# A change to a kernel

A Trainium2 kernel in raw Bass for eight cores. Each change is traced through the code before it is run; then its result is given, and at the end why.

## The inputs

From the reference program:

~~~python
D_MODEL = 1024
BATCH = 8
SEQ = 2048
DEPTH = 1
DEC_BATCH = 128
DEC_SEQ = 1
PAST_LEN = 16384
D_MIX = D_MODEL
D_RET = D_MIX // 2
D_LRU = D_MIX - D_RET
N_RET_HEADS = 4
RET_HEAD_DIM = D_RET // N_RET_HEADS
N_LRU_BLOCKS = 8
LRU_BLOCK = D_LRU // N_LRU_BLOCKS
CONV_LRU = 4
CONV_FFN = 3
D_FF = ((8 * D_MODEL // 3 + 127) // 128) * 128
CHUNK = 128
ROPE_BASE = 10000.0
LRU_C = 8.0
EPS = 1e-6
N_MOD = 6
D_PROJ = 4 * D_RET + 2 * D_LRU
def setup_inputs(seed: int = 0) -> dict:
    key = jax.random.key(seed)
    ks = jax.random.split(key, 40)
    f32 = jnp.float32
    nrm = lambda k, shape, s: jax.random.normal(k, shape, f32) * s
    L = DEPTH
    u = jax.random.uniform(ks[20], (L, D_LRU), f32, 0.9, 0.999)
    sa = u ** (1.0 / LRU_C)
    lam = jnp.log(sa) - jnp.log1p(-sa)
    return {
        "x_prompt": nrm(ks[0], (BATCH, SEQ, D_MODEL), 1.0),
        "x_sample": nrm(ks[1], (DEC_BATCH, DEC_SEQ, D_MODEL), 1.0),
        "c_prompt": nrm(ks[2], (BATCH, D_MODEL), 1.0),
        "c_sample": nrm(ks[3], (DEC_BATCH, D_MODEL), 1.0),
        "state_ret": nrm(ks[4], (L, DEC_BATCH, N_RET_HEADS, RET_HEAD_DIM, RET_HEAD_DIM), 0.5),
        "state_lru_h": nrm(ks[5], (L, DEC_BATCH, D_LRU), 0.5),
        "state_lru_conv": nrm(ks[6], (L, DEC_BATCH, CONV_LRU - 1, D_LRU), 1.0),
        "state_ffn_conv": nrm(ks[7], (L, DEC_BATCH, CONV_FFN - 1, D_FF), 1.0),
        "w_ada": nrm(ks[8], (L, D_MODEL, N_MOD * D_MODEL), 0.3 * D_MODEL ** -0.5),
        "b_ada": nrm(ks[9], (L, N_MOD * D_MODEL), 0.02),
        "g_mix": 1.0 + nrm(ks[10], (L, D_MODEL), 0.02),
        "w_in": nrm(ks[11], (L, D_MODEL, D_PROJ), D_MODEL ** -0.5),
        "conv_lru_w": nrm(ks[12], (L, CONV_LRU, D_LRU), CONV_LRU ** -0.5),
        "conv_lru_b": nrm(ks[13], (L, D_LRU), 0.02),
        "w_r": nrm(ks[14], (L, N_LRU_BLOCKS, LRU_BLOCK, LRU_BLOCK), LRU_BLOCK ** -0.5),
        "b_r": nrm(ks[15], (L, D_LRU), 0.02),
        "w_i": nrm(ks[16], (L, N_LRU_BLOCKS, LRU_BLOCK, LRU_BLOCK), LRU_BLOCK ** -0.5),
        "b_i": nrm(ks[17], (L, D_LRU), 0.02),
        "lam": lam,
        "w_out": nrm(ks[18], (L, D_MIX, D_MODEL), D_MIX ** -0.5),
        "g_ffn": 1.0 + nrm(ks[19], (L, D_MODEL), 0.02),
        "w_up_conv": nrm(ks[21], (L, D_MODEL, D_FF), D_MODEL ** -0.5),
        "w_up_gate": nrm(ks[22], (L, D_MODEL, D_FF), D_MODEL ** -0.5),
        "conv_ffn_w": nrm(ks[23], (L, CONV_FFN, D_FF), CONV_FFN ** -0.5),
        "conv_ffn_b": nrm(ks[24], (L, D_FF), 0.02),
        "w_down": nrm(ks[25], (L, D_FF, D_MODEL), D_FF ** -0.5),
        "g_final": 1.0 + nrm(ks[26], (D_MODEL,), 0.02),
    }
~~~

## The kernel

This version passes the check below. Parts that the changes do not touch are left out, as marked.

~~~python
import math
from contextlib import ExitStack
import numpy as np
import concourse.bass as bass
import concourse.mybir as mybir
from concourse.bass_utils import run_bass_kernel_spmd
F32 = mybir.dt.float32
BF16 = mybir.dt.bfloat16
AF = mybir.ActivationFunctionType
ALU = mybir.AluOpType
AX = mybir.AxisListType
D = 1024
# ... lines 13 to 17 left out
NT = 16
# ... lines 19 to 22 left out
def _consts():
# ... lines 24 to 31 left out
    cos = np.cos(ang).astype(np.float32).astype(np.float64)
    sin = np.sin(ang).astype(np.float32).astype(np.float64)
    log_g = np.log(1.0 - 2.0 ** (-5.0 - np.arange(4, dtype=np.float64)))
    inner = (np.arange(SEQ) % 512 + 1.0)[:, None]
    dec = np.concatenate([np.exp(inner * log_g[None, :]), (128.0 ** -0.5) * np.exp(-inner * log_g[None, :])], axis=1)
    tab = np.stack([dec[:, :, None] * cos[:, None, :], dec[:, :, None] * sin[:, None, :]], axis=1)
    c["rope"] = np.ascontiguousarray(tab.astype(np.float32))
    c["g512"] = [float(np.exp(512.0 * log_g[h])) for h in range(4)]
    c["g1"] = [float(np.exp(log_g[h])) for h in range(4)]
    angS = (np.float32(PAST_LEN) * inv_freq).astype(np.float32)
    cs = np.cos(angS).astype(np.float32)
    sn = np.sin(angS).astype(np.float32)
    sc = np.float32(128.0 ** -0.5)
    c["rotS"] = np.stack([cs, sn, cs * sc, sn * sc]).astype(np.float32)
    return c
CONST = _consts()
VFM = {}
_off = 0
for _n, _w in [("g_mix", 8), ("g_ffn", 8), ("g_fin", 8), ("clw", 16), ("clb", 4), ("b_r", 4), ("b_i", 4), ("lam", 4),
               ("cfw", 66), ("cfb", 22), ("b_ada", 48)]:
    VFM[_n] = (_off, _w)
    _off += _w
NVFM = _off
class Tick:
    def __init__(self, sem):
        self.sem = sem
        self.n = 0
    def __call__(self, inst):
        inst.then_inc(self.sem, 1)
        self.n += 1
        return self.n
class Fills:
    def __init__(self):
        self.n = {}
        self.place = {}
    def add(self, bank, *key):
        k = self.n.get(bank, 0)
        self.n[bank] = k + 1
        self.place[(bank,) + key] = k + 1
        return k
    def up(self, bank, *key):
        return self.place[(bank,) + key]
BANKS = ["01", "0", "1", "2", "3", "4", "5", "6", "7"]
# ... lines 75 to 81 stand in the diff
       "scan", "hc", "cat", "xci", "xcb", "bnd", "gsf", "xm"]
    + ["s_sq", "s_rs", "s_h", "s_xl", "s_qk", "s_xc", "s_qT", "s_qm", "s_krbf", "s_tg", "s_th", "s_la", "s_m", "s_hl", "s_vpe",
       "s_osum", "s_vg", "s_prod", "s_pow", "s_ret", "s_x1", "s_sq2", "s_rs2", "s_h2", "s_uc", "s_gl", "s_aT", "s_y", "s_sq3",
       "s_rs3", "s_yo"]
    + ["d_u%d" % k for k in range(6)] + ["d_u0%d" % c for c in range(4)] + ["d_u4%d" % c for c in range(4)] + ["d_dn0", "d_dn1", "d_gfin", "d_scf", "d_cfs", "d_rp", "d_ya0", "d_ya1", "d_xl0", "d_xl1", "d_xl2", "d_xl3", "yadd", "d_yp0", "d_yp1"]
    + ["u_init", "u_gelu", "u_bnd", "ysq", "yrs", "yo"]
)
def declare(nc):
    d = {}
    def din(name, shape):
        d[name] = nc.dram_tensor(name, list(shape), F32, kind="ExternalInput").ap()
    def dout(name, shape):
        d[name] = nc.dram_tensor(name, list(shape), F32, kind="ExternalOutput").ap()
    din("xp", [SEQ, D])
    din("xsT", [128, 8, NS])
    din("cT", [128, 8, 17])
    din("st_ret", [NS, 4, 128, 128])
    din("st_hT", [128, 4, NS])
    din("st_clT", [128, 4, 3, NS])
    din("st_cfT", [128, NFF, 2, NS])
    din("w_ada0", [128, 4, 4096])
    din("w_ada", [32, 128, 1024])
    din("w_in", [128, 6, 4096])
    din("w_out", [D, D])
    din("w_upc", [NFF, 128, 1024])
    din("w_upg", [NFF, 128, 1024])
    din("w_dn", [DFF, D])
    din("wr_bd", [128, 4, 128])
    din("wi_bd", [128, 4, 128])
    din("vfm", [128, NVFM])
    din("row_g_final", [D])
    for n in ["ident", "maskT", "rope", "rotS"]:
        din("c_" + n, CONST[n].shape)
    dout("yp", [SEQ, D])
    dout("ysT", [128, 8, NS])
    dout("o_retp", [4, 128, 128])
    dout("o_hpT", [128, 4])
    dout("o_clpT", [128, 4, 3])
    dout("o_cfpT", [128, NFF, 2])
    dout("o_rets", [NS, 4, 128, 128])
    dout("o_hsT", [128, 4, NS])
# ... lines 123 to 127 left out
def allocate(nc, es):
    B = {}
# ... lines 130 to 135 left out
    def at(off, name, shape, dt=F32):
        n = size[dt]
        for w in shape[1:]:
            n *= w
        off = (off + 31) // 32 * 32
        B[name] = nc.alloc_sbuf_tensor_at("sb_" + name, list(shape), dt, offset=off)
        return off + n
    o = base
    for name, shape, dt in [
        ("ident", [128, 128], F32), ("identb", [128, 128], BF16), ("ones", [128, 128], F32), ("vfm", [128, NVFM], F32),
        ("modT", [128, 6, 8, 17], F32), ("gsm", [128, 8], F32), ("gsf", [128, 8], F32), ("cf", [128, 4], F32),
# ... lines 147 to 152 left out
        ("s_hT", [128, 8, NS], BF16), ("xsT", [128, 8, NS], F32), ("s_sq", [128, 8, NS], F32), ("s_xn", [128, 8, NS], F32),
        ("s_ms", [128, NS], F32), ("s_rs", [128, NS], F32), ("s_x1", [128, 8, NS], F32), ("ucar", [128, NFF, 2], F32),
# ... lines 155 to 197 left out
        at(ht + i * 8192, "hT%d" % i, [128, 8, 512], BF16)
    at(ht + 8192, "wc3", [128, 4, 8, 128], BF16)
    m1 = ht + 16384
    at(m1, "m1", [128, 1024])
    at(m1 + 4096, "tab", [128, 2, 8, 64])
    at(m1, "wg3", [128, 4, 8, 128], BF16)
    rot = m1 + 8192
    for i in range(2):
        at(rot + 2048 * i, "rot%d" % i, [128, 1024], BF16)
        at(rot + 4096 + 2048 * i, "qkT%d" % i, [128, 8, 128], BF16)
        at(rot + 8192 + 4096 * i, "catl%d" % i, [128, 4, 512], BF16)
        at(rot + 20480 + 1024 * i, "v_bf%d" % i, [128, 512], BF16)
    for i in range(4):
        at(rot + 16384 + 1024 * i, "catr%d" % i, [128, 4, 128], BF16)
        at(rot + 4096 * i, "xe%d" % i, [128, D])
    at(rot, "aT", [128, NFF, 512], BF16)
    x1t = rot + 22528
    for i in range(2):
        at(x1t + 4096 * i, "x1t%d" % i, [128, D])
        at(x1t + 4096 * i, "yt%d" % i, [128, D])
    at(x1t, "wada1", [128, 8, 512], BF16)
    p = x1t
    for n, w in [("f_us", 1), ("f_gs", 1), ("f_cs", 2), ("f_uc", 1)]:
        p = at(p, n, [128, NFF, w * NS])
    at(p, "f_aT", [128, NFF, NS], BF16)
    gm = x1t + 8192
    at(gm, "gate_m", [128, D])
    at(gm, "gate_f", [128, D])
    xt = gm + 4096
    at(xt, "xt", [128, D])
    for name, off in [("xl0", xt), ("xl1", xt + 6144), ("xl2", xt + 10240), ("xl3", ht)]:
        at(off, name, [128, D])
    at(xt + 4096, "h", [128, D], BF16)
    at(xt + 6144, "gs_row", [128, D])
    at(xt + 10240, "sh_row", [128, D])
    st = xt + 14336
    at(st, "s_S", [128, 4, 4, 128])
    at(st, "s_tmp", [NS, 512])
    for i in range(4):
        at(st + 2048 + 1024 * i, "s_m%d" % i, [NS, 4, 64])
    at(st + 6144, "s_rot", [NS, 4, 64])
# ... lines 239 to 244 stand in the diff
    at(w0, "wada0", [128, 8, 512], BF16)
    at(w0, "s_vg", [NS, 4, 4, 128], BF16)
    at(w0 + 4096, "s_QM", [128, 4, 4, NS])
    at(w0 + 5120, "s_krbf", [NS, 512], BF16)
    at(w0 + 6144, "s_vbf", [NS, 512], BF16)
    at(w0 + 7168, "s_qT", [128, 4, NS])
    for i in range(2):
        at(w0 + 4096 * i, "xr%d" % (i + 2), [128, D])
    at(w0, "wc5", [128, 2, 8, 128], BF16)
    at(w0 + 4096, "wg5", [128, 2, 8, 128], BF16)
    m2 = w0 + 8192
    at(m2, "m2", [128, 1024])
    for i in range(2):
        at(m2 + 2048 * i, "ac%d" % (i + 1), [128, 512])
    at(m2, "junk", [128, D], BF16)
    at(m2 + 2048, "junk3", [128, D], BF16)
    at(xt, "s_c", [128, 8, 17])
    return B
def V(B, name):
    o, w = VFM[name]
    return B["vfm"][:, o:o + w]
def h4(ap):
    return ap.rearrange("p (h d) -> p h d", h=4)
def cols(i, w=128):
    return slice(i * w, (i + 1) * w)
def over(ap, n):
    return ap.unsqueeze(2).broadcast_to([ap.shape[0], ap.shape[1], n])
def xbuf(B, T):
    return B["xe%d" % T] if T < 4 else B["xt"]
def xsem(S, T):
    return S["d_xe%d" % T] if T < 4 else S["d_xt"]
def xloads(T):
    return 16 if T < 4 else 16 * (T - 3)
def norm_out(B, T):
    return B["hT%d" % ((T // 4) % 2)] if T < NT else B["hT0"]
LAST_BANKS = ["0", "1", "7"]
SQ_AT = [(8, 20), (5, 11), (5, 11)]
SCALE_AT = [(10, 22), (7, 13), (7, 13)]
def out_banks(T):
    if T < 11:
        return ("3", "2")
    n = 2 * (T - 11)
    return LAST_BANKS[n % 3], LAST_BANKS[(n + 1) % 3]
def sp_program(e, G, B, S, F):
    e.dma_start(out=B["s_c"][:], in_=G["cT"]).then_inc(S["d_c"], 16)
    e.dma_start(out=B["vfm"][:], in_=G["vfm"]).then_inc(S["d_vfm"], 16)
    e.dma_start(out=B["ident"][:], in_=G["c_ident"]).then_inc(S["d_ident"], 16)
    for T in range(4):
        e.dma_start(out=xbuf(B, T)[:], in_=G["xp"][cols(T), :]).then_inc(xsem(S, T), 16)
    e.dma_start(out=B["tab"][:], in_=G["c_rope"][cols(0)]).then_inc(S["d_tab"], 16)
    e.wait_ge(S["scT"], 1)
    sp_load_x(e, G, B, S, 4)
    e.dma_start(out=B["maskT"][:], in_=G["c_maskT"]).then_inc(S["d_mask"], 16)
    e.dma_start(out=B["xsT"][:], in_=G["xsT"]).then_inc(S["d_xs"], 16)
    e.dma_start(out=B["s_h0"][:], in_=G["st_hT"]).then_inc(S["d_sst"], 16)
    e.dma_start(out=B["s_cl"][:], in_=G["st_clT"]).then_inc(S["d_sst"], 16)
    e.dma_start(out=B["s_rot"][:], in_=G["c_rotS"].partition_broadcast(NS)).then_inc(S["d_rot"], 16)
    for tau in range(NT):
        sp_slot(e, G, B, S, F, tau)
    sp_tail(e, G, B, S, F)
    sp_ffn(e, G, B, S, F)
    e.wait_ge(S["d_out"], 16 * 3)
    e.wait_ge(S["d_outT"], 16 * 4)
    e.wait_ge(S["d_cfs"], 32)
    e.wait_ge(S["d_rp"], 16)
    e.wait_ge(S["d_So"], 64)
    e.wait_ge(S["d_yp0"], 16 * 8)
    e.wait_ge(S["d_yp1"], 16 * 9)
def sp_load_x(e, G, B, S, T):
    if T >= 5:
        e.wait_ge(S["hh"], T - 4)
    if T < NT:
        src = G["xp"][cols(T), :]
    else:
        t = T - NT
        if t < 12:
            e.wait_ge(S["d_x1st%d" % (t % 2)], 16 * (t // 2 + 1))
        else:
            e.wait_ge(S["d_x1r"], 64)
        src = G["x1_scr"][cols(t), :]
    e.dma_start(out=B["xt"][:], in_=src).then_inc(S["d_xt"], 16)
def sp_store_x1(e, G, B, S, T):
    e.wait_ge(S["d_acc%d" % (T % 2)], 16 * (T // 2 + 1))
    e.dma_start(out=G["x1_scr"][cols(T), :], in_=B["x1t%d" % (T % 2)][:]).then_inc(S["d_x1st%d" % (T % 2)], 16)
def sp_slot(e, G, B, S, F, tau):
    if tau >= 12:
        sp_store_S(e, G, B, S, F, tau - 12)
    if tau + 5 < NT + 4:
        sp_load_x(e, G, B, S, tau + 5)
    if tau == 11:
        e.wait_ge(S["s_prod"], 1)
        sp_load_S(e, G, B, S, 0)
# ... lines 337 to 344 stand in the diff
    if tau == 9:
        e.wait_ge(S["s_xl"], 1)
        e.wait_ge(S["d_sst"], 32)
        e.dma_start(out=G["o_clsT"][:, :, 0:2, :], in_=B["s_cl"][:, :, 1:3, :]).then_inc(S["d_outT"], 16)
        e.dma_start(out=G["o_clsT"][:, :, 2, :], in_=B["s_xl"][:]).then_inc(S["d_outT"], 16)
    if tau == 14:
        e.wait_ge(S["s_hl"], 1)
        e.dma_start(out=G["o_hsT"], in_=B["s_a"][:]).then_inc(S["d_outT"], 16)
def sp_tail(e, G, B, S, F):
    sp_load_x(e, G, B, S, NT + 4)
    e.wait_ge(S["hc"], 16)
    e.dma_start(out=G["o_hpT"], in_=B["hcar"][:]).then_inc(S["d_out"], 16)
    e.dma_start(out=G["o_clpT"], in_=B["xcar"][:]).then_inc(S["d_out"], 16)
    e.wait_ge(S["free7"], F.up("7", "kv", NT - 1))
    e.dma_start(out=G["o_retp"].rearrange("h k v -> k h v"), in_=h4(B["Z"][:, :])).then_inc(S["d_rp"], 16)
    sp_store_x1(e, G, B, S, 10)
    for T in range(12, 16):
        e.wait_ge(S["d_xr%d" % (T - 12)], 16)
        e.dma_start(out=G["x1_scr"][cols(T), :], in_=B["xr%d" % (T - 12)][:]).then_inc(S["d_x1r"], 16)
        if T == 13:
            sp_store_x1(e, G, B, S, 11)
def sp_store_S(e, G, B, S, F, g):
    e.wait_ge(S["free4"], F.up("4", "skv", g, 3))
    e.dma_start(out=G["o_rets"][4 * g:4 * g + 4].rearrange("b h k v -> k b h v"), in_=B["s_S"][:]).then_inc(S["d_So"], 16)
def sp_load_S(e, G, B, S, g):
    e.dma_start(out=B["s_S"][:], in_=G["st_ret"][4 * g:4 * g + 4].rearrange("b h k v -> k b h v")).then_inc(S["d_S"], 16)
def sp_ffn(e, G, B, S, F):
    for s in range(NST):
        if s >= 1:
            sp_store_y(e, G, B, S, 4 * s - 1)
        if s + 1 < NST:
            sp_load_x(e, G, B, S, NT + 4 * s + 5)
        if s == 0:
            sp_sample_ffn(e, G, B, S, F)
            e.wait_ge(S["full7"], F.up("7", "swo"))
            e.wait_ge(S["d_outT"], 16 * 3)
            e.dma_start(out=B["gfin"][:], in_=G["row_g_final"].partition_broadcast(128)).then_inc(S["d_gfin"], 16)
        if s + 1 < NST:
            sp_load_x(e, G, B, S, NT + 4 * s + 6)
            sp_load_x(e, G, B, S, NT + 4 * s + 7)
        if s + 2 < NST:
# ... lines 386 to 417 left out
def pe_program(e, B, S, F):
    e.wait_ge(S["scT"], 1)
    for hb in range(4):
        pe_ada(e, B, S, F, hb)
        if hb == 0:
            e.wait_ge(S["d_ident"], 16)
        if hb < 2:
            e.wait_ge(S["free5"], F.up("5", "ada", hb))
            pe_row(e, B, S, F, "23"[hb], ("sh", hb), hb, lambda k: B["modT"][:, 0, k, 16:17])
# ... lines 427 to 430 left out
    for T in range(4):
        pe_x(e, B, S, F, T)
    for tau in range(NT):
# ... lines 434 to 448 left out
def pe_ada(e, B, S, F, hb):
    w = B["wada%d" % ADA_BUF[hb]]
    e.wait_ge(S["d_w%d" % ADA_BUF[hb]], 16 * ADA_NTH[hb])
    pe_fill(e, S, F, "5", "ada", hb)
# ... lines 453 to 461 left out
def pe_x(e, B, S, F, T):
    if T < 4:
        e.wait_ge(S["h0"], T + 1)
# ... lines 465 to 477 left out
def pe_L1(e, B, S, F, i):
    s, c = divmod(i, 4)
    hT = B["hT%d" % (s % 2)]
    e.wait_ge(S["free5"], F.up("5", "x", 4 * s + 3))
# ... lines 482 to 496 left out
    T = tau
# ... lines 498 to 526 left out
def pe_qk(e, B, S, F, T):
    e.wait_ge(S["free5"], F.up("5", "x", T))
# ... lines 529 to 542 left out
def pe_o_kv(e, B, S, F, T):
# ... lines 544 to 554 left out
    for h in range(4):
        i = e.matmul(B["ps7"][:, cols(h)], B["rot%d" % a][:, cols(4 + h)], B["v_bf%d" % a][:, cols(h)],
# ... lines 557 to 577 left out
def pe_qkT(e, B, S, F, T):
    e.wait_ge(S["rot"], T + 1)
    pe_fill(e, S, F, "6", "qkT", T)
    pb = B["ps6"][:, :].bitcast(BF16)
    for h in range(8):
        i = e.transpose(pb[:, cols(h)], B["rot%d" % (T % 2)][:, cols(h)], B["identb"][:])
# ... lines 584 to 589 left out
def pe_bg(e, B, S, F, tau):
    if tau in ADA_SLOT:
# ... lines 592 to 596 left out
    if tau in (2, 3):
        e.wait_ge(S["free5"], F.up("5", "ada", 2 + tau))
        pe_row(e, B, S, F, "5", ("gm", tau - 2), tau - 2, lambda k: B["modT"][:, 2, k, 16:17])
    if 3 <= tau <= 6:
        j = tau - 3
        e.wait_ge(S["s_h"], 1)
# ... lines 603 to 625 left out
    if tau == 11:
        for half in range(2):
            e.wait_ge(S["free5"], F.up("5", "ada", 6 + half))
            pe_row(e, B, S, F, "5", ("fsh", half), half, lambda k: B["modT"][:, 3, k, 16:17])
        e.wait_ge(S["gsf"], 1)
        for half in range(2):
            pe_row(e, B, S, F, "5", ("fgs", half), half, lambda k: B["gsf"][:, k:k + 1])
# ... lines 633 to 661 left out
def pe_ffn(e, B, S, F):
    for s in range(NST):
        e.wait_ge(S["free5"], F.up("5", "x", NT + 4 * s + 3))
# ... lines 665 to 717 left out
def pe_ffn_bg(e, B, S, F, s, m):
    if (s, m) == (0, 15):
        for half in range(2):
            e.wait_ge(S["free5"], F.up("5", "ada", 10 + half))
            pe_row(e, B, S, F, "5", ("gf", half), half, lambda k: B["modT"][:, 5, k, 16:17])
# ... lines 723 to 761 left out
def act_program(e, B, S, F):
    c = Tick(S["act"])
    e.wait_ge(S["d_c"], 16)
    e.activation(B["scT"][:], B["s_c"][:], AF.Silu).then_inc(S["scT"], 1)
    e.wait_ge(S["d_vfm"], 16)
    n = c(e.activation(B["sp"][:], V(B, "lam"), AF.Exp, scale=-1.0))
    e.wait_ge(S["act"], n)
    e.activation(B["sp"][:], B["sp"][:], AF.Ln, bias=1.0).then_inc(S["sp"], 1)
    e.wait_ge(S["d_ident"], 16)
    e.activation(B["identb"][:], B["ident"][:], AF.Copy).then_inc(S["identb"], 1)
    for T in range(4):
        act_square(e, B, S, F, T, B["he%d" % T][:])
# ... lines 774 to 777 left out
    act_square(e, B, S, F, 4, B["h"][:])
    for T in range(4):
        act_x(e, B, S, F, T)
    e.wait_ge(S["d_xs"], 16)
    e.activation(B["s_sq"][:], B["xsT"][:], AF.Square).then_inc(S["s_sq"], 1)
    for tau in range(NT):
# ... lines 784 to 792 left out
def act_square(e, B, S, F, T, junk):
    e.wait_ge(xsem(S, T), xloads(T))
    if T >= 1:
        e.wait_ge(S["sq"], T)
    if T >= 4:
        e.wait_ge(S["rr"], T - 3)
    e.activation(junk, xbuf(B, T)[:], AF.Square, accum_out=B["ss"][:, T % 4:T % 4 + 1]).then_inc(S["sq"], 1)
def act_x(e, B, S, F, T):
    e.wait_ge(S["full5"], F.up("5", "x", T))
    e.activation(norm_out(B, T)[:, :, cols(T % 4)], B["ps5"][:, :].bitcast(BF16).rearrange("p (k t) -> p k t", k=8), AF.Copy
                 ).then_inc(S["free5"], 1)
def act_gates(e, B, S, F, i):
# ... lines 805 to 808 left out
    e.activation(B["u"][:], B["ps5"][:, :], AF.Tanh, bias=B["hb_r"][:, k:k + 1], scale=0.5).then_inc(S["free5"], 1)
    e.wait_ge(S["full6"], F.up("6", "L2", i))
    e.activation(B["ig"][:], B["ps6"][:, :], AF.Tanh, bias=B["hb_i"][:, k:k + 1], scale=0.5).then_inc(S["free6"], 1)
def act_decay(e, B, S, F, i, c):
    k = i % 4
    u = B["u"]
    e.wait_ge(S["free5"], F.up("5", "L2", i))
    n = c(e.activation(B["aa"][:], u[:], AF.Exp, scale=B["hcf"][:, k:k + 1], bias=B["hcf"][:, k:k + 1]))
    e.wait_ge(S["act"], n)
    n = c(e.activation(u[:], u[:], AF.Exp, scale=B["cf"][:, k:k + 1], bias=B["cf"][:, k:k + 1]))
    e.wait_ge(S["act"], n)
    e.activation(u[:], u[:], AF.Sqrt, scale=-0.25, bias=B["quarter"][:, 0:1]).then_inc(S["sqr"], 1)
def act_L1(e, B, S, F, i):
    k = i % 4
    if i >= 2:
        e.wait_ge(S["cat"], i - 1)
        e.wait_ge(S["hc"], i - 1)
    e.wait_ge(S["full2"], F.up("2", "L1", i))
    o = VFM["clw"][0] + k * 4 + 3
    e.activation(B["xc%d" % (i % 2)][:], B["ps2"][:, :], AF.Identity, scale=B["vfm"][:, o:o + 1],
                 bias=V(B, "clb")[:, k:k + 1]).then_inc(S["xci"], 1)
    e.wait_ge(S["full3"], F.up("3", "L1", i))
    e.activation(B["gl%d" % (i % 2)][:], B["ps3"][:, :], AF.Gelu_apprx_tanh).then_inc(S["free3"], 1)
def act_gn(e, B, S, F, T):
    e.wait_ge(S["rs"], T + 1)
    if T >= 1:
        e.wait_ge(S["ret"], T)
    for h in range(4):
        i = e.activation(B["gn"][:, cols(h)], B["ps4"][:, cols(h)], AF.Identity, scale=B["rs"][:, h:h + 1],
                         bias=B["nb"][:, h:h + 1])
    i.then_inc(S["free4"], 1)
def act_catr(e, B, S, F, T, bank):
    e.wait_ge(S["full" + bank], F.up(bank, "retT", T))
    if T >= 4:
        done = out_banks(T - 4)[1]
        e.wait_ge(S["full" + done], F.up(done, "O", T - 4))
    e.activation(B["catr%d" % (T % 4)][:].rearrange("p a b -> p (a b)"), B["ps" + bank][:, :].bitcast(BF16)[:, 0:512], AF.Copy
                 ).then_inc(S["free" + bank], 1)
def act_slot(e, B, S, F, tau, c):
    T = tau
    if tau >= 1:
        act_gates(e, B, S, F, tau - 1)
        act_decay(e, B, S, F, tau - 1, c)
    if T != 1:
        act_L1(e, B, S, F, T)
    e.wait_ge(S["full6"], F.up("6", "qkT", T))
    e.activation(B["qkT%d" % (T % 2)][:].rearrange("p a b -> p (a b)"), B["ps6"][:, :].bitcast(BF16), AF.Copy
                 ).then_inc(S["free6"], 1)
    if tau >= 1:
# ... lines 858 to 863 stand in the diff
    e.wait_ge(S["full1"], F.up("1", "vg", T))
# ... lines 865 to 871 stand in the diff
    act_bg(e, B, S, F, tau, c)
def act_bg(e, B, S, F, tau, c):
    if tau in (2, 3):
        act_row(e, B, S, F, "5", "gm", tau - 2, B["gate_m"])
    if 3 <= tau <= 6:
        j = tau - 3
        e.wait_ge(S["full5"], F.up("5", "sp", j))
        e.activation(B["s_proj"][:, cols(j, 512)], B["ps5"][0:NS, :], AF.Copy).then_inc(S["free5"], 1)
    if tau == 7:
        e.wait_ge(S["s_xl"], 1)
        e.activation(B["s_gl"][:].rearrange("p a b -> p (a b)"), B["ps5"][:, 4 * NS:8 * NS], AF.Gelu_apprx_tanh
                     ).then_inc(S["free5"], 1)
    if tau == 9:
        e.wait_ge(S["full5"], F.up("5", "ada", 11))
        e.wait_ge(S["s_qk"], 1)
        e.activation(B["s_krbf"][:], B["s_proj"][:, 512:1024], AF.Copy)
        e.activation(B["s_vbf"][:], B["s_proj"][:, 1024:1536], AF.Copy).then_inc(S["s_krbf"], 1)
        e.activation(B["s_tmp"][:], B["s_proj"][:, 1536:2048], AF.Tanh, scale=0.5).then_inc(S["s_tg"], 1)
    if tau == 10:
        e.wait_ge(S["free5"], F.up("5", "sg"))
        n = c(e.activation(B["s_g"][:], B["s_g"][:], AF.Tanh, scale=0.5))
        e.wait_ge(S["act"], n)
        e.activation(B["s_t"][:], B["s_g"][:, 0:4, :], AF.Copy).then_inc(S["s_th"], 1)
    if tau == 12:
        e.wait_ge(S["s_la"], 1)
        e.activation(B["s_a"][:], B["s_t"][:], AF.Exp)
        n = c(e.activation(B["s_m"][:], B["s_t"][:], AF.Exp, scale=2.0))
        e.wait_ge(S["act"], n)
        e.activation(B["s_m"][:], B["s_m"][:], AF.Sqrt, scale=-0.25, bias=B["quarter"][:, 0:1]).then_inc(S["s_m"], 1)
    if tau == 11:
        e.wait_ge(S["hs"], NT)
        e.wait_ge(S["hh"], NT - 4)
        for half in range(2):
            act_row(e, B, S, F, "5", "fsh", half, B["sh_row"])
        for half in range(2):
            act_row(e, B, S, F, "5", "fgs", half, B["gs_row"])
def act_ffn(e, B, S, F, c):
    cfw, cfb = VFM["cfw"][0], VFM["cfb"][0]
    for s in range(NST):
        for m in range(NFF + 1):
# ... lines 912 to 937 left out
            if s + 1 < NST and m in SQ_AT[s]:
                act_square(e, B, S, F, NT + 4 * s + 4 + SQ_AT[s].index(m), B["aT"][:, 20:22, :].rearrange("p a b -> p (a b)"))
            act_ffn_bg(e, B, S, F, s, m)
        e.wait_ge(S["free6"], F.up("6", "g", s, NFF - 1))
        if s + 1 < NST:
# ... lines 943 to 950 left out
            act_square(e, B, S, F, X + 2, B["junk"][:])
            act_x(e, B, S, F, X + 2)
            act_ysq(e, B, S, 4 * s, B["junk3"][:])
            act_square(e, B, S, F, X + 3, B["junk"][:])
# ... lines 955 to 989 left out
def dve_program(e, B, S, F):
# ... lines 991 to 994 left out
    e.tensor_scalar(B["hb_r"][:], V(B, "b_r"), 0.5, None, ALU.mult)
    e.tensor_scalar(B["hb_i"][:], V(B, "b_i"), 0.5, None, ALU.mult)
    for hb in range(4):
        dve_ada(e, B, S, F, hb)
        if hb >= 2:
            k = 4 * (hb - 2)
            e.wait_ge(S["free5"], F.up("5", "ada", hb))
            e.scalar_tensor_tensor(B["gsm"][:, k:k + 4], B["modT"][:, 1, k:k + 4, 16], 1.0, V(B, "g_mix")[:, k:k + 4], ALU.add,
                                   ALU.mult).then_inc(S["gsmh"], 1)
    for T in range(4):
        dve_scale(e, B, S, F, T)
        e.wait_ge(S["free3"], F.up("3", "sh", 1))
        e.wait_ge(S["hs"], T + 1)
        e.tensor_tensor(B["he%d" % T][:], xbuf(B, T)[:], B["sh_row"][:], ALU.add).then_inc(S["h0"], 1)
    for tau in range(NT):
        dve_slot(e, B, S, F, tau, c)
    dve_x1(e, B, S, F, 10, 1)
    dve_ret(e, B, S, F, NT - 2)
    dve_bn(e, B, S, F, NT - 1, c)
    dve_kv(e, B, S, F, NT - 1, c)
    dve_x1(e, B, S, F, 11, 0)
    dve_x1(e, B, S, F, 11, 1)
    dve_fin(e, B, S, F, NT - 1, c)
    dve_ffn(e, B, S, F, c)
def dve_ada(e, B, S, F, hb):
    e.wait_ge(S["full5"], F.up("5", "ada", hb))
    k = 4 * (hb % 2)
    e.tensor_tensor(B["modT"][:, hb // 2, k:k + 4, :], B["ps5"][:, 0:68].rearrange("p (c n) -> p c n", c=4),
                    over(V(B, "b_ada")[:, 4 * hb:4 * hb + 4], 17), ALU.add).then_inc(S["free5"], 1)
def dve_scale(e, B, S, F, T):
    if T == 0:
        e.wait_ge(S["free3"], F.up("3", "gs", 1))
    if T == NT:
        e.wait_ge(S["free5"], F.up("5", "fgs", 1))
    e.wait_ge(S["rr"], T + 1)
    x = xbuf(B, T)
    e.scalar_tensor_tensor(x[:], x[:], B["rstd"][:, T % 4:T % 4 + 1], B["gs_row"][:], ALU.mult, ALU.mult).then_inc(S["hs"], 1)
def dve_fin(e, B, S, F, i, c):
    s, k = divmod(i, 4)
    u, ig, xc = B["u"], B["ig"], B["xc%d" % (i % 2)]
    e.wait_ge(S["sqr"], i + 1)
    e.wait_ge(S["free2"], F.up("2", "L1", i))
    if s == 0:
        c(e.memset(u[:, 0:1], 0.5))
    n = c(e.scalar_tensor_tensor(ig[:], ig[:], 1.0, xc[:], ALU.add, ALU.mult))
    e.wait_ge(S["dve"], n)
    n = c(e.tensor_tensor(ig[:], ig[:], u[:], ALU.mult))
    e.wait_ge(S["xcb"], i + 1)
    e.wait_ge(S["dve"], n)
    init = 0.0 if s == 0 else B["hcar"][:, k:k + 1]
    e.tensor_tensor_scan(xc[:], B["aa"][:], ig[:], init, ALU.mult, ALU.add).then_inc(S["scan"], 1)
    e.wait_ge(S["scan"], i + 1)
# ... lines 1047 to 1059 stand in the diff
    e.wait_ge(S["free01"], F.up("01", "qk", T))
    e.tensor_tensor(B["rot%d" % (T % 2)][:], B["m1"][:], B["m2"][:], ALU.add).then_inc(S["rot"], 1)
def dve_kv(e, B, S, F, T, c):
    s, t = divmod(T, 4)
    sb = B["S_bf%d" % (T % 2)]
    Z = B["Z"]
    e.wait_ge(S["full7"], F.up("7", "kv", T))
    if t < 3:
        if s == 0:
            e.tensor_copy(sb[:], B["ps7"][:, :]).then_inc(S["free7"], 1)
        else:
            e.tensor_tensor(sb[:], B["ps7"][:, :], Z[:], ALU.add).then_inc(S["free7"], 1)
        return
    src = B["ps7"][:, :]
    if s > 0:
        e.wait_ge(S["free7"], F.up("7", "kv", T - 1))
        n = c(e.tensor_tensor(Z[:], src, Z[:], ALU.add))
        e.wait_ge(S["dve"], n)
        src = Z[:]
    for h in range(4):
        i = e.tensor_scalar(Z[:, cols(h)], src[:, cols(h)], CONST["g512"][h], None, ALU.mult)
    if T == NT - 1:
        i.then_inc(S["free7"], 1)
        return
    e.wait_ge(S["dve"], c(i))
    e.tensor_copy(sb[:], Z[:]).then_inc(S["free7"], 1)
def dve_bn(e, B, S, F, T, c):
    e.wait_ge(S["full4"], F.up("4", "o", T))
    if T >= 1:
        e.wait_ge(S["rs"], T)
    for h in range(4):
        i = e.bn_stats(B["stats"][:, h, :], B["ps4"][:, cols(h)])
    e.wait_ge(S["dve"], c(i))
    for h in range(4):
        i = e.bn_aggr(B["mv"][:, h, :], B["stats"][:, h, :])
    e.wait_ge(S["dve"], c(i))
    e.tensor_scalar(B["vpe"][:], B["mv"][:, :, 1], EPS, 4.0, ALU.add, ALU.mult).then_inc(S["rs_in"], 1)
def dve_conv(e, B, S, F, i, c):
    s, k = divmod(i, 4)
    xc = B["xc%d" % (i % 2)]
    e.wait_ge(S["xci"], i + 1)
    if s > 0:
        e.wait_ge(S["bnd"], i - 3)
        n = c(e.tensor_tensor(xc[:, 0:3], xc[:, 0:3], B["bnd"][:, k, :], ALU.add))
        e.wait_ge(S["dve"], n)
    for sh in (1, 2, 3):
        o = VFM["clw"][0] + k * 4 + 3 - sh
        n = c(e.scalar_tensor_tensor(xc[:, sh:512], B["ps2"][:, 0:512 - sh], B["vfm"][:, o:o + 1], xc[:, sh:512], ALU.mult,
                                     ALU.add))
        if sh < 3:
            e.wait_ge(S["dve"], n)
    e.tensor_copy(B["xcar"][:, k, :], B["ps2"][:, 509:512]).then_inc(S["free2"], 1)
def dve_x1(e, B, S, F, T, half):
    a = T % 2
    bank = out_banks(T)[half]
    e.wait_ge(S["full" + bank], F.up(bank, "O", T))
    if half == 0:
        if T == 0:
            e.wait_ge(S["free5"], F.up("5", "gm", 1))
            e.wait_ge(S["full5"], F.up("5", "ada", 8))
        elif T >= 2:
            e.wait_ge(S["d_x1st%d" % a], 16 * (T // 2))
    e.tensor_tensor(B["x1t%d" % a][:, cols(half, 512)], B["ps" + bank][:, :], B["gate_m"][:, cols(half, 512)], ALU.mult
                    ).then_inc(S["free" + bank], 1)
def dve_x1_last(e, B, S, F, T):
    if T == 12:
        e.wait_ge(S["d_So"], 64)
    for half, bank in enumerate(out_banks(T)):
        e.wait_ge(S["full" + bank], F.up(bank, "O", T))
        e.tensor_tensor(B["xr%d" % (T - 12)][:, cols(half, 512)], B["ps" + bank][:, :], B["gate_m"][:, cols(half, 512)], ALU.mult
                        ).then_inc(S["free" + bank], 1)
def dve_ret(e, B, S, F, t):
    e.wait_ge(S["free4"], F.up("4", "o", t))
    e.wait_ge(S["free1"], F.up("1", "vg", t))
# ... lines 1134 to 1148 stand in the diff
        dve_kv(e, B, S, F, tau - 1, c)
    if T != 1:
        dve_conv(e, B, S, F, T, c)
# ... lines 1152 to 1194 stand in the diff
        e.tensor_tensor(B["s_g"][:], B["ps5"][:, 0:8 * NS].rearrange("p (a b) -> p a b", a=8), over(B["vfm"][:, o:o + 8], NS),
# ... lines 1196 to 1201 stand in the diff
        e.wait_ge(S["dve"], n)
        n = c(e.tensor_tensor(B["s_tmp"][:], pr[:, 0:512], pr[:, 512:1024], ALU.mult))
        e.wait_ge(S["dve"], n)
        e.tensor_reduce(B["s_qk"][:], h4(B["s_tmp"][:, :]), AX.X, ALU.add).then_inc(S["s_prod"], 1)
    if tau == 11:
        pr = B["s_proj"]
        e.wait_ge(S["s_prod"], 1)
        e.wait_ge(S["s_th"], 1)
        n = c(e.scalar_tensor_tensor(B["s_t"][:], B["s_t"][:], 1.0, over(B["hcf"][:, :], NS), ALU.add, ALU.mult))
        e.wait_ge(S["dve"], n)
        e.scalar_tensor_tensor(B["s_g"][:, 4:8, :], B["s_g"][:, 4:8, :], 1.0, B["s_xc"][:], ALU.add, ALU.mult
                               ).then_inc(S["s_la"], 1)
        e.tensor_tensor(h4(pr[:, 0:512]), h4(pr[:, 1024:1536]), over(B["s_qk"][:, :], 128), ALU.mult).then_inc(S["s_osum"], 1)
    if tau == 13:
        ig = B["s_g"][:, 4:8, :]
        e.wait_ge(S["s_m"], 1)
        e.wait_ge(S["d_sst"], 32)
        e.wait_ge(S["s_la"], 1)
        c(e.tensor_tensor(ig, ig, B["s_m"][:], ALU.mult))
        n = c(e.tensor_tensor(B["s_a"][:], B["s_a"][:], B["s_h0"][:], ALU.mult))
        e.wait_ge(S["dve"], n)
        n = c(e.tensor_tensor(B["s_a"][:], B["s_a"][:], ig, ALU.add))
        e.wait_ge(S["dve"], n)
        e.tensor_tensor(B["s_catT"][:, 4:8, :], B["s_a"][:], B["s_gl"][:], ALU.mult).then_inc(S["s_hl"], 1)
def dve_s_group(e, B, S, F, g):
    st, osum = B["s_S"], B["s_proj"][:, 0:512]
    e.wait_ge(S["full5"], F.up("5", "so", g))
    e.wait_ge(S["s_osum"], g + 1)
    e.tensor_tensor(osum, B["ps5"][0:NS, :], osum, ALU.add).then_inc(S["free5"], 1)
    if g < 3:
        e.wait_ge(S["free5"], F.up("5", "so", g))
        e.nop().then_inc(S["s_osum"], 1)
    for h in range(4):
        bank = SKV_BANK[h]
        e.wait_ge(S["full" + bank], F.up(bank, "skv", g, h))
        e.scalar_tensor_tensor(st[:, :, h, :], st[:, :, h, :], CONST["g1"][h],
                               B["ps" + bank][:, :].rearrange("p (b v) -> p b v", b=4), ALU.mult, ALU.add
                               ).then_inc(S["free" + bank], 1)
def dve_s_norm(e, B, S, src, j, g, c):
    c(e.tensor_tensor(B["s_xn"][:], B[src][:], B["s_rs"][:, :].unsqueeze(1).broadcast_to([128, 8, NS]), ALU.mult))
    n = c(e.scalar_tensor_tensor(B["s_sq"][:], B["modT"][:, j + 1, :, 0:NS], 1.0, over(V(B, g), NS), ALU.add, ALU.mult))
    e.wait_ge(S["dve"], n)
    n = c(e.tensor_tensor(B["s_xn"][:], B["s_xn"][:], B["s_sq"][:], ALU.mult))
    e.wait_ge(S["dve"], n)
    return e.tensor_tensor(B["s_hT"][:], B["s_xn"][:], B["modT"][:, j, :, 0:NS], ALU.add)
def dve_s_rope(e, B, S, F, c):
    e.wait_ge(S["d_rot"], 16)
    e.wait_ge(S["free5"], F.up("5", "sp", 1))
    n = 0
    for j in range(2):
        x = h4(B["s_proj"][:, cols(j, 512)])
        cosb = B["s_rot"][:, 2 * j:2 * j + 1, :].broadcast_to([NS, 4, 64])
        sinb = B["s_rot"][:, 2 * j + 1:2 * j + 2, :].broadcast_to([NS, 4, 64])
        if n:
            e.wait_ge(S["dve"], n)
        e.tensor_tensor(B["s_m0"][:], x[:, :, 0:64], cosb, ALU.mult)
        e.tensor_tensor(B["s_m1"][:], x[:, :, 64:128], sinb, ALU.mult)
        e.tensor_tensor(B["s_m2"][:], x[:, :, 0:64], sinb, ALU.mult)
        n = c(e.tensor_tensor(B["s_m3"][:], x[:, :, 64:128], cosb, ALU.mult))
        e.wait_ge(S["dve"], n)
        e.tensor_tensor(x[:, :, 0:64], B["s_m0"][:], B["s_m1"][:], ALU.subtract)
        i = e.tensor_tensor(x[:, :, 64:128], B["s_m2"][:], B["s_m3"][:], ALU.add)
        if j == 0:
            n = c(i)
    i.then_inc(S["s_qk"], 1)
def dve_s_conv(e, B, S, c):
    w = V(B, "clw").rearrange("p (c k) -> p c k", k=4)
    e.wait_ge(S["d_sst"], 32)
    e.wait_ge(S["s_xl"], 1)
    n = c(e.tensor_tensor(B["s_xc"][:], B["s_xl"][:], over(w[:, :, 3], NS), ALU.mult))
    e.wait_ge(S["dve"], n)
    n = c(e.tensor_tensor(B["s_xc"][:], B["s_xc"][:], over(V(B, "clb"), NS), ALU.add))
    for k in range(3):
        c(e.tensor_tensor(B["s_a"][:], B["s_cl"][:, :, k, :], over(w[:, :, k], NS), ALU.mult))
        e.wait_ge(S["dve"], c.n)
        n = c(e.tensor_tensor(B["s_xc"][:], B["s_xc"][:], B["s_a"][:], ALU.add))
        e.wait_ge(S["dve"], n)
    e.tensor_copy(B["s_xcb"][:], B["s_xc"][:]).then_inc(S["s_xc"], 1)
def dve_ffn(e, B, S, F, c):
    cfw = VFM["cfw"][0]
    for s in range(NST):
        for m in range(NFF + 1):
# ... lines 1284 to 1311 left out
            if s + 1 < NST and m in SCALE_AT[s]:
                dve_scale(e, B, S, F, NT + 4 * s + 4 + SCALE_AT[s].index(m))
# ... lines 1314 to 1318 left out
        for t in range(4):
# ... lines 1320 to 1322 left out
            for cb in range(2):
# ... lines 1324 to 1329 left out
                if T == 0 and cb == 0:
                    e.wait_ge(S["free5"], F.up("5", "gf", 1))
# ... lines 1332 to 1340 left out
            if s + 1 < NST and t < 2:
                dve_scale(e, B, S, F, NT + 4 * s + 6 + t)
# ... lines 1343 to 1345 left out
def dve_s_up(e, B, S, F, c):
    w = V(B, "cfw").rearrange("p (m k) -> p m k", k=3)
# ... lines 1348 to 1358 left out
    e.tensor_tensor(uc[:], uc[:], over(V(B, "cfb"), NS), ALU.add).then_inc(S["s_uc"], 1)
# ... lines 1360 to 1362 left out
def dve_s_down(e, B, S, F):
    e.wait_ge(S["full7"], F.up("7", "sdn"))
    e.tensor_tensor(B["s_xn"][:], B["ps7"][:, 0:8 * NS].rearrange("p (a b) -> p a b", a=8), B["modT"][:, 5, :, 0:NS], ALU.mult
# ... lines 1366 to 1377 left out
def dve_ffn_bg(e, B, S, F, s, m, c):
    if (s, m) == (0, 2):
        osum = B["s_proj"][:, 0:512]
        e.wait_ge(S["free5"], F.up("5", "so", 3))
# ... lines 1382 to 1399 left out
    if (s, m) == (0, 11):
        e.wait_ge(S["full7"], F.up("7", "swo"))
        e.tensor_tensor(B["s_x1"][:], B["ps7"][:, 0:8 * NS].rearrange("p (a b) -> p a b", a=8), B["modT"][:, 2, :, 0:NS], ALU.mult
                        ).then_inc(S["free7"], 1)
        e.wait_ge(S["free7"], F.up("7", "swo"))
        e.tensor_tensor(B["s_x1"][:], B["s_x1"][:], B["xsT"][:], ALU.add).then_inc(S["s_x1"], 1)
# ... lines 1406 to 1408 left out
    if (s, m) == (0, 17):
        e.wait_ge(S["s_rs2"], 1)
        dve_s_norm(e, B, S, "s_x1", 3, "g_ffn", c).then_inc(S["s_h2"], 1)
# ... lines 1412 to 1414 left out
    if (s, m) == (1, 18):
        e.wait_ge(S["s_rs3"], 1)
        n = c(e.tensor_tensor(B["s_xn"][:], B["s_xn"][:], B["s_rs"][:, :].unsqueeze(1).broadcast_to([128, 8, NS]), ALU.mult))
        e.wait_ge(S["dve"], n)
        e.tensor_tensor(B["s_xn"][:], B["s_xn"][:], over(V(B, "g_fin"), NS), ALU.mult).then_inc(S["s_yo"], 1)
# ... lines 1420 to 1424 left out
    for T in range(4):
# ... lines 1426 to 1435 left out
    for T in range(4):
# ... lines 1437 to 1443 left out
    for tau in range(NT):
# ... lines 1445 to 1449 left out
def pool_load_ada(e, G, B, S, F, hb):
    if hb >= 4:
        e.wait_ge(S["full5"], F.up("5", "ada", ADA_BEFORE[hb]))
# ... lines 1453 to 1471 left out
    if tau in ADA_LOAD:
# ... lines 1473 to 1490 left out
def pool_tail(e, G, B, S, F, c):
# ... lines 1492 to 1496 left out
    e.wait_ge(S["rot"], NT)
# ... lines 1498 to 1502 left out
    for T in range(12, NT):
# ... lines 1504 to 1547 left out
def pool_bg(e, G, B, S, F, tau, c):
    if tau == 1:
        e.wait_ge(S["free5"], F.up("5", "ss1"))
        e.tensor_tensor(B["s_rs"][:], B["s_ms"][:], B["nhalf"][:], ALU.pow).then_inc(S["s_rs"], 1)
    if 10 <= tau <= 13:
        pool_s_masks(e, B, S, F, tau - 10, c)
def pool_s_masks(e, B, S, F, g, c):
    if g == 0:
        e.wait_ge(S["free5"], F.up("5", "sqT"))
# ... lines 1557 to 1581 left out
def pool_ffn(e, G, B, S, F, c):
# ... lines 1583 to 1596 left out
    w = V(B, "cfw").rearrange("p (m k) -> p m k", k=3)
    for s in range(NST):
# ... lines 1599 to 1601 left out
        if s + 1 < NST:
            if s == 0:
                e.wait_ge(S["free7"], F.up("7", "ss2"))
                e.tensor_tensor(B["s_rs"][:], B["s_ms"][:], B["nhalf"][:], ALU.pow).then_inc(S["s_rs2"], 1)
# ... lines 1606 to 1609 left out
        if s == 1:
            e.wait_ge(S["free7"], F.up("7", "ss3"))
            e.tensor_tensor(B["s_rs"][:], B["s_ms"][:], B["nhalf"][:], ALU.pow).then_inc(S["s_rs3"], 1)
# ... lines 1613 to 1657 left out
    G = declare(nc)
    F = Fills()
    with ExitStack() as es:
        B = allocate(nc, es)
        S = {n: es.enter_context(nc.semaphore(n)) for n in SEMS}
# ... lines 1663 to 1703 left out
def kernel(x_prompt, x_sample, c_prompt, c_sample, state_ret, state_lru_h, state_lru_conv, state_ffn_conv,
           w_ada, b_ada, g_mix, w_in, conv_lru_w, conv_lru_b, w_r, b_r, w_i, b_i, lam, w_out, g_ffn,
# ... lines 1706 to 1712 left out
    vfm = np.concatenate([_fm(f(g_mix)[0]), _fm(f(g_ffn)[0]), _fm(f(g_final)), clw_fm, _fm(f(conv_lru_b)[0]),
# ... lines 1714 to 1724 left out
    for i in range(N_CORES):
# ... lines 1726 to 1728 left out
        m["xsT"] = _fmt(f(x_sample)[sl, 0, :], 8)
# ... lines 1730 to 1754 left out
~~~

## The check

Each version is built for the chip and then run in the instruction-level simulator with its race detector on. The run must end, and the outputs must be finite and agree with the reference within bounds. A version can fail by a data race, a semaphore race, a deadlock, NaN or inf, wrong values, a read of memory that it has not written, or a refusal by the build. The simulator fills memory that was never written with NaN and refuses most reads of bytes that still belong to an earlier tile.

## Change 1, to the kernel above

~~~diff
--- before.py
+++ after.py
@@ -75,7 +75,7 @@
 SEMS = (
     ["full" + b for b in BANKS] + ["free" + b for b in BANKS]
     + ["dve", "act", "pool"]
-    + ["d_ident", "d_vfm", "d_c", "d_xs", "d_mask", "d_rot", "d_sst", "d_tab", "d_xt", "d_xe0", "d_xe1", "d_xe2", "d_xe3",
+    + ["d_ident", "d_vfm", "d_c", "d_xs", "d_mask", "d_rot", "d_sst", "d_tab", "d_tab1", "d_xt", "d_xe0", "d_xe1", "d_xe2", "d_xe3",
        "d_w0", "d_w1", "d_w2", "d_w3", "d_wri", "d_wout"] + ["d_win%d" % j for j in range(6)]
     + ["d_acc0", "d_acc1", "d_x1st0", "d_x1st1", "d_xr0", "d_xr1", "d_xr2", "d_xr3", "d_x1r", "d_out", "d_outT", "d_S", "d_So"]
     + ["identb", "sp", "cst", "scT", "mods", "gsmh", "row", "sq", "rr", "hs", "h0", "hh", "rs_in", "rs", "ret", "rot", "tg", "sqr",
@@ -239,6 +239,7 @@
     at(st + 8192, "s_proj", [NS, 2048])
     for i in range(2):
         at(st + 4096 * i, "xr%d" % i, [128, D])
+    at(st + 8192 + 2048, "tab1", [128, 2, 8, 64])
     at(st, "wc4", [128, 4, 8, 128], BF16)
     at(st + 8192, "wg4", [128, 4, 8, 128], BF16)
     w0 = st + 16384
@@ -337,8 +338,8 @@
     if 12 <= tau <= 14:
         e.wait_ge(S["d_So"], 16 * (tau - 11))
         sp_load_S(e, G, B, S, tau - 11)
-    if tau + 1 < NT:
-        e.wait_ge(S["rot"], tau + 1)
+    if 1 <= tau and tau + 1 < NT:
+        e.wait_ge(S["rot"], 1 if tau == 1 else tau + 1)
         e.dma_start(out=B["tab"][:], in_=G["c_rope"][cols(tau + 1)]).then_inc(S["d_tab"], 16)
     if 6 <= tau:
         sp_store_x1(e, G, B, S, tau - 6)
@@ -858,6 +859,7 @@
         act_gn(e, B, S, F, tau - 1)
     act_x(e, B, S, F, tau + 4)
     if T == 0:
+        act_square(e, B, S, F, 5, B["h"][:])
         act_L1(e, B, S, F, 1)
     e.wait_ge(S["full0"], F.up("0", "vg", T))
     e.activation(B["v_bf%d" % (T % 2)][:], B["ps0"][:, :], AF.Copy).then_inc(S["free0"], 1)
@@ -865,7 +867,7 @@
     if T >= 2:
         e.wait_ge(S["ret"], T - 1)
     e.activation(B["sg%d" % (T % 2)][:], B["ps1"][:, :], AF.Tanh, scale=0.5).then_inc(S["tg"], 1)
-    if tau + 5 < NT + 4:
+    if 1 <= tau and tau + 5 < NT + 4:
         act_square(e, B, S, F, tau + 5, B["h"][:])
     if tau >= 2:
         act_catr(e, B, S, F, tau - 2, "6")
@@ -1047,13 +1049,17 @@
     e.tensor_copy(B["hcar"][:, k:k + 1], xc[:, 511:512]).then_inc(S["hc"], 1)
 def dve_rope(e, B, S, F, T):
     e.wait_ge(S["full01"], F.up("01", "qk", T))
-    e.wait_ge(S["d_tab"], 16 * (T + 1))
+    if T == 1:
+        e.wait_ge(S["d_tab1"], 16)
+    else:
+        e.wait_ge(S["d_tab"], 16 * max(T, 1))
     if T >= 1:
         e.wait_ge(S["rot"], T)
     v = B["ps01"][:, :].rearrange("p (h t d) -> p h t d", h=8, t=2)
     m1 = B["m1"][:, :].rearrange("p (h t d) -> p h t d", h=8, t=2)
     m2 = B["m2"][:, :].rearrange("p (h t d) -> p h t d", h=8, t=2)
-    cos, sin = B["tab"][:, 0], B["tab"][:, 1]
+    tab = B["tab1" if T == 1 else "tab"]
+    cos, sin = tab[:, 0], tab[:, 1]
     e.tensor_tensor(m1, v, cos.unsqueeze(2).broadcast_to([128, 8, 2, 64]), ALU.mult)
     e.scalar_tensor_tensor(m2[:, :, 0, :], v[:, :, 1, :], -1.0, sin, ALU.mult, ALU.mult)
     e.tensor_tensor(m2[:, :, 1, :], v[:, :, 0, :], sin, ALU.mult).then_inc(S["free01"], 1)
@@ -1134,15 +1140,14 @@
     if t >= 2:
         e.wait_ge(S["full6"], F.up("6", "retT", t - 2))
     e.tensor_tensor(B["ret%d" % (t % 2)][:], B["gn"][:], B["sg%d" % (t % 2)][:], ALU.mult).then_inc(S["ret"], 1)
-BG_EARLY = (5, 6, 7, 10)
 def dve_slot(e, B, S, F, tau, c):
     T = tau
     if tau >= 6:
         dve_x1(e, B, S, F, tau - 6, 1)
     if tau >= 2:
         dve_ret(e, B, S, F, tau - 2)
-    dve_scale(e, B, S, F, tau + 4)
     if T != 1:
+        dve_scale(e, B, S, F, tau + 4)
         dve_rope(e, B, S, F, T)
     if tau >= 1:
         dve_bn(e, B, S, F, tau - 1, c)
@@ -1152,43 +1157,35 @@
     if T == 0:
         dve_rope(e, B, S, F, 1)
         dve_conv(e, B, S, F, 1, c)
+        dve_scale(e, B, S, F, 5)
     if tau >= 1:
         dve_fin(e, B, S, F, tau - 1, c)
-    if tau in BG_EARLY:
-        dve_bg(e, B, S, F, tau, c)
+    if tau >= 5:
+        dve_bg_out(e, B, S, F, tau)
     e.wait_ge(S["full4"], F.up("4", "sc", T))
     if T == 0:
         e.wait_ge(S["d_mask"], 16)
     e.tensor_tensor(h4(B["PT"][:, :]), h4(B["ps4"][:, :]), B["maskT"][:, :].unsqueeze(1).broadcast_to([128, 4, 128]), ALU.mult
                     ).then_inc(S["free4"], 1)
+    if tau < 5:
+        dve_bg_out(e, B, S, F, tau)
     sg = B["sg%d" % (T % 2)]
     e.wait_ge(S["tg"], T + 1)
     e.scalar_tensor_tensor(sg[:], sg[:], 1.0, B["ps1"][:, :], ALU.add, ALU.mult).then_inc(S["free1"], 1)
-    if tau not in BG_EARLY:
-        dve_bg(e, B, S, F, tau, c)
+    dve_bg(e, B, S, F, tau, c)
     if 11 <= tau <= 14:
         dve_s_group(e, B, S, F, tau - 11)
     if tau >= 5:
         dve_x1(e, B, S, F, tau - 5, 0)
-def dve_bg(e, B, S, F, tau, c):
+def dve_bg_out(e, B, S, F, tau):
     if tau in ADA_SLOT:
         dve_ada(e, B, S, F, ADA_SLOT[tau])
-    if tau == 6:
-        e.wait_ge(S["free5"], F.up("5", "ada", 9))
-        e.scalar_tensor_tensor(B["gsf"][:], B["modT"][:, 4, :, 16], 1.0, V(B, "g_ffn"), ALU.add, ALU.mult).then_inc(S["gsf"], 1)
     if tau == 1:
         e.wait_ge(S["full5"], F.up("5", "ss1"))
         e.tensor_scalar(B["s_ms"][:], B["ps5"][:, 0:NS], 1.0 / D, EPS, ALU.mult, ALU.add).then_inc(S["free5"], 1)
-    if tau == 2:
-        e.wait_ge(S["s_rs"], 1)
-        dve_s_norm(e, B, S, "xsT", 0, "g_mix", c).then_inc(S["s_h"], 1)
     if tau == 7:
         e.wait_ge(S["full5"], F.up("5", "lg"))
         e.tensor_copy(B["s_xl"][:].rearrange("p a b -> p (a b)"), B["ps5"][:, 0:4 * NS]).then_inc(S["s_xl"], 1)
-    if tau == 8:
-        dve_s_rope(e, B, S, F, c)
-    if tau == 9:
-        dve_s_conv(e, B, S, c)
     if tau == 10:
         o = VFM["b_r"][0]
         e.wait_ge(S["full5"], F.up("5", "sg"))
@@ -1196,6 +1193,18 @@
                         ALU.add).then_inc(S["free5"], 1)
         e.wait_ge(S["full5"], F.up("5", "sqT"))
         e.tensor_copy(B["s_qT"][:].rearrange("p h b -> p (h b)"), B["ps5"][:, 0:4 * NS]).then_inc(S["free5"], 1)
+def dve_bg(e, B, S, F, tau, c):
+    if tau == 6:
+        e.wait_ge(S["free5"], F.up("5", "ada", 9))
+        e.scalar_tensor_tensor(B["gsf"][:], B["modT"][:, 4, :, 16], 1.0, V(B, "g_ffn"), ALU.add, ALU.mult).then_inc(S["gsf"], 1)
+    if tau == 2:
+        e.wait_ge(S["s_rs"], 1)
+        dve_s_norm(e, B, S, "xsT", 0, "g_mix", c).then_inc(S["s_h"], 1)
+    if tau == 8:
+        dve_s_rope(e, B, S, F, c)
+    if tau == 9:
+        dve_s_conv(e, B, S, c)
+    if tau == 10:
         pr = B["s_proj"]
         e.wait_ge(S["s_tg"], 1)
         n = c(e.scalar_tensor_tensor(pr[:, 1536:2048], B["s_tmp"][:], 1.0, pr[:, 1536:2048], ALU.add, ALU.mult))
~~~

### Trace

1. The diff, hunk by hunk.
 - `SEMS`: adds the name `d_tab1`.
 - `allocate`: adds `tab1`, [128, 2, 8, 64] F32, at `st + 8192 + 2048`, which lies inside the range of `s_proj`, [NS, 2048] at `st + 8192`, and the range of `wg4`.
 - `sp_slot`: the `tab` reload is guarded by `1 <= tau`, and at tau 1 its wait drops from `rot` >= 2 to `rot` >= 1.
 - `act_slot`: `act_square` for tile 5 moves up in slot 0, between `act_x(4)` and `act_L1(1)`.
 - `act_slot`: the old place of the square is skipped at tau 0.
 - `dve_rope`: T = 1 waits on `d_tab1` >= 16 and reads `tab1`; other T wait on `d_tab` >= 16 * max(T, 1) and read `tab`.
 - `dve_slot`: `dve_scale(5)` moves from slot 1 to slot 0, after `dve_rope(1)` and `dve_conv(1)`; `BG_EARLY` goes.
 - `dve_slot` and `dve_bg`: the bank 5 evacuations split off into `dve_bg_out`, called before the `sc` mask product from tau 5 on and after it below 5; the rest stays in `dve_bg`.

2. The loads of `tab`, counted by hand. `sp_program` issues one load, `in_=G["c_rope"][cols(0)]`, with `d_tab` at 16. In `sp_slot`, tau 0 now issues nothing. Tau 1 issues rows `cols(2)` and brings `d_tab` to 32; tau 2 issues `cols(3)`, 48; tau 14 issues `cols(15)`, 16 * 15 = 240. The waits: T = 0 needs 16, T = 2 needs 32, T = 3 needs 48, T = 15 needs 240. These counts agree for every T except 1, which no longer uses this semaphore.

3. Is the tau 1 reload safe with `rot` >= 1? It overwrites `tab` while T = 1 may still be running. `rot` reaches 1 with the last operation of `dve_rope(0)`, the sum of `m1` and `m2`. Before that sum stands `e.wait_ge(S["free01"], F.up("01", "qk", T))`, and `free01` is incremented by the last product. The first product, also a reader of `tab`, precedes it on the VectorE queue, and the Trainium skill's PSUM page calls that queue strict FIFO. T = 1 reads `tab1` instead. So the overwrite has no reader left.

4. Who writes `tab1`, under that name, before `dve_rope(1)` reads it? The name and the semaphore are both new here. Within the diff, `tab1` appears in the `at(...)` line and in `tab = B["tab1" if T == 1 else "tab"]`. `d_tab1` appears in `SEMS` and in `e.wait_ge(S["d_tab1"], 16)`. No `dma_start` in the diff has `B["tab1"]` as destination, and no line carries `.then_inc(S["d_tab1"], 16)`.

5. Could a line outside the diff do it? `sp_program` is printed whole from the `s_c` load to the last wait: its loads are `s_c`, `vfm`, `ident`, the four `xe` tiles, `tab`, `xt`, `maskT`, `xsT`, `s_h0`, `s_cl` and `s_rot`. None is for rows `cols(1)` of `c_rope`. The left-out lines are the same before and after, and in the earlier version `S` was built from a `SEMS` without `d_tab1` and `B` had no `tab1`; a lookup of either would have failed while that passing version was built. The hunk offsets also leave no gap: the shifts run 0, +1, +1, +2, +2, +6, +5, +5, each explained by the hunk before it. So no producer exists for this semaphore.

6. The consequence followed through slot 0. VectorE runs `dve_scale(4)`, then `dve_rope(0)`, whose wait of `d_tab` >= 16 is met by the load in `sp_program`. `dve_conv(0)` follows. Then `if T == 0: dve_rope(e, B, S, F, 1)` waits for `full01` and next for `d_tab1` >= 16. The semaphore stays at 0. VectorE never gets past this wait, so `rot` stays at 1.

7. How the others stop. SP at tau 1 meets `rot` >= 1, and at tau 2 it asks for `rot` >= 3, which never arrives. PE in `pe_qkT` for T = 1 waits on `rot` >= 2. ACT in slot 0 ends up waiting on VectorE work: the `tg` of slot 0 can still finish, but `act_gates` and the later steps need fills that depend on the stopped queue. SP's final waits, such as `d_out` >= 48, are never met. The run cannot end.

8. Can something fail before that wait? The moved `act_square(5)` writes its junk into `B["h"]`. It stands after `act_x(4)`, which waits on `full5` of fill `("x", 4)`, so PE has finished transposing `h` of tile 4. `xt` is reloaded only after `hh` >= 1 by `sp_load_x(5)`, and the square waits for `d_xt` >= 32 as well as `sq` >= 5 and `rr` >= 2. That closes its printed side. The Pool lines that write `h` and increment `rr` are left out.

9. Does moving `dve_scale(5)` matter? It stands behind the stalled `dve_rope(1)`, so it never issues. The same holds for `dve_bg_out` in every slot, because VectorE does not reach the `sc` product of slot 0. The bank 5 order between PE and VectorE in later slots is therefore never exercised.

10. The overlap of `tab1` with `s_proj` and `wg4`. `act_bg` writes `s_proj` from tau 3, far beyond the stall, and no transfer into `tab1` exists to collide with anything. The read of unwritten bytes that would follow the wait also does not happen, since the wait comes first. In space, `tab1` takes 4096 bytes from `st + 10240` to `st + 14336`, below `w0 = st + 16384`, so the allocation does not grow.

11. Weighing. The missing increment of `d_tab1` holds on every schedule and is met in VectorE's slot 0, before the other moved code. The read of unwritten `tab1` is hidden behind it, and no printed line gives an earlier race. The forecast is a hang at `e.wait_ge(S["d_tab1"], 16)`.

Verdict before the run: it deadlocks (chance of passing: 2 in 100).

### Result

The version deadlocked.

~~~text
DeadlockException: Deadlock detected!
simulate(): machine quiescent with 5 timeline(s) still parked — deadlock:
  Core 0: DVE is stuck at I-7980 (EventSemaphore, just before kernel.py:1063): d_tab1 (Sem129) is 0 and must be >= 16. Nothing found on this core adds to it.
  Core 0: ACT is stuck at I-6603 (EventSemaphore, just before kernel.py:865): full0 (Sem101) is 0 and must be >= 1. PE I-527 (Matmult, kernel.py:477) would add 1, but comes 9 instructions after I-518, where PE is stuck; 32 more instructions would add to it.
  Core 0: PL is stuck at I-10082 (EventSemaphore, just before kernel.py:1479): hs (Sem169) is 5 and must be >= 6. DVE I-7995 (TensorScalarPtr, kernel.py:1033) would add 1, but comes 15 instructions after I-7980, where DVE is stuck; 26 more instructions would add to it.
  Core 0: PE is stuck at I-518 (EventSemaphore, just before kernel.py:477): free01 (Sem109) is 1 and must be >= 2. DVE I-7984 (TensorTensor, kernel.py:1065) would add 1, but comes 4 instructions after I-7980, where DVE is stuck; 14 more instructions would add to it.
  Core 0: SP is stuck at I-6327 (EventSemaphore, just before kernel.py:326): hh (Sem171) is 1 and must be >= 2. PL I-10084 (TensorTensor, kernel.py:1479) would add 1, but comes 2 instructions after I-10082, where PL is stuck; 26 more instructions would add to it.
~~~

## Trying a fix

Steps 4 to 6 found it: DVE at I-7980 waits for `d_tab1` (Sem129) >= 16 at 0, and nothing adds to it. The missing producer is a load of rows `cols(1)` into `tab1`; `sp_program` is the place, as slot 0 already reads them.

~~~diff
--- before.py
+++ after.py
@@ -294,4 +294,5 @@
         e.dma_start(out=xbuf(B, T)[:], in_=G["xp"][cols(T), :]).then_inc(xsem(S, T), 16)
     e.dma_start(out=B["tab"][:], in_=G["c_rope"][cols(0)]).then_inc(S["d_tab"], 16)
+    e.dma_start(out=B["tab1"][:], in_=G["c_rope"][cols(1)]).then_inc(S["d_tab1"], 16)
     e.wait_ge(S["scT"], 1)
     sp_load_x(e, G, B, S, 4)
~~~

The load waits for nothing, brings `d_tab1` to 16 and writes all of `tab1`. `act_bg` writes the shared bytes of `s_proj` only from tau 4, behind `s_h` of VectorE's slot 2, so after `dve_rope(1)`. What remains is a left-out buffer on those bytes at the start, and the moved bank 5 evacuations, whose order against left-out PE lines the hang kept from running. Both seem less likely than a pass. Chance of passing: 82 in 100.

The patched version passed the check.

The pass confirms the cause and that loading `tab1` at the start with no wait met no race in the simulator; the patched version was not run on a chip. The patch cures the fault: it supplies data and count, adds no wait and gives up no part of the change. The load could likely stand in `sp_slot` at tau 0, after `sp_load_x`, where the old reload was issued; no run tested that.

## Why change 1 failed

A wait needs an increment, and a buffer needs a writer before its reader. The rule comes from the code and the message. Before the change one buffer served every tile: `sp_slot` issued the reload for T = 1 at tau 0, and `dve_rope` waited for 16 * (T + 1). A chip would hang too; the debugging page of the Trainium skill names an unsatisfiable semaphore wait as a cause of hangs.

The trace in hindsight. Steps 4 to 6 decided it.

Step 7 is false on three engines. It says of ACT "the `tg` of slot 0 can still finish"; the message shows ACT stuck on `full0` >= 1, before the `tg` activation. It says "SP at tau 1 meets `rot` >= 1, and at tau 2 it asks for `rot` >= 3"; SP stops earlier, at `hh` >= 2, the wait of `sp_load_x` for tile 6 in tau 1, ahead of the `rot` line. It has PE wait on `rot` >= 2; PE stands at `free01` >= 2.

The list of shifts in step 5 is wrong: the nine hunk headers give 0, 0, +1, +1, +2, +2, +6, +5 and -3, which still leave no gap. Step 8 left Pool's lines open, and step 9 the bank 5 order; the patched version keeps the moved square and the moved evacuations and passed the check, race detector included.

To carry over. When a change gives one consumer its own buffer and semaphore, find the transfer that fills that buffer and adds to that semaphore before tracing the reordered code around it.
